# A change to a kernel

A Trainium2 kernel in raw Bass. Each change is traced through the code before it is run; then its result is given, and at the end why.

## The inputs

From the reference program:

~~~python
D_MODEL = 1024
BATCH = 1
SEQ = 1024
DEPTH = 1
DEC_BATCH = 8
DEC_SEQ = 8
PAST_LEN = 4096
PAGE_SIZE = 128
ATTN_HEADS = 4
QK_DIM = 64
V_DIM = 2 * QK_DIM
ATTN_WIDTH = ATTN_HEADS * V_DIM
QK_COLS = ATTN_HEADS * 2 * QK_DIM
ROT_DIM = QK_DIM // 4
ROPE_THETA = 500000.0
Q_BLOCK = 128
RG_WIDTH = D_MODEL - ATTN_WIDTH
RG_BLOCKS = 8
RG_BLOCK_W = RG_WIDTH // RG_BLOCKS
RG_C = 8.0
CONV_WIDTH = 4
MIX_WIDTH = ATTN_WIDTH + RG_WIDTH
IN_WIDTH = 2 * QK_COLS + ATTN_WIDTH + 2 * RG_WIDTH
PEER_HEADS = 8
PEER_KEYS = 128
PEER_EXPERTS = PEER_KEYS * PEER_KEYS
PEER_TOPK = 16
PEER_QHALF = 128
PEER_BLOCK = 128
PLE_DIM = 256
LN_EPS = 1e-5
DEEPNORM_ALPHA = (2.0 * DEPTH) ** 0.25
DEEPNORM_BETA = (8.0 * DEPTH) ** -0.25
kernel_name = 'hybrid_diffattn_rglru_peer_step'
~~~

The reference program's inputs, by name, type and shape:

~~~text
x_prompt: float32 [1, 1024, 1024]
x_sample: float32 [8, 8, 1024]
p_prompt: float32 [1, 1, 1024, 256]
p_sample: float32 [1, 8, 8, 256]
cache_k: float32 [1, 320, 128, 4, 128]
cache_v: float32 [1, 320, 128, 4, 128]
state_h: float32 [1, 8, 512]
state_conv: float32 [1, 8, 3, 512]
page_table: int32 [8, 32]
w_in: float32 [1, 1024, 2560]
lambda_q1: float32 [1, 64]
lambda_k1: float32 [1, 64]
lambda_q2: float32 [1, 64]
lambda_k2: float32 [1, 64]
subln_g: float32 [1, 128]
conv_w: float32 [1, 4, 512]
conv_b: float32 [1, 512]
rg_wa: float32 [1, 8, 64, 64]
rg_ba: float32 [1, 512]
rg_wx: float32 [1, 8, 64, 64]
rg_bx: float32 [1, 512]
rg_lambda: float32 [1, 512]
w_out: float32 [1, 1024, 1024]
ln1_g: float32 [1, 1024]
ln1_b: float32 [1, 1024]
peer_wq: float32 [1, 1024, 2048]
peer_keys: float32 [1, 8, 2, 128, 128]
peer_u: float32 [1, 16384, 1024]
peer_v: float32 [1, 16384, 1024]
ln2_g: float32 [1, 1024]
ln2_b: float32 [1, 1024]
ple_w: float32 [1, 256, 1024]
ple_gate_w: float32 [1, 1024, 1024]
ple_gate_b: float32 [1, 1024]
~~~

## The kernel

This version passes the check below. Parts that the changes do not touch are left out, as marked.

~~~python
import math
from collections import namedtuple
from contextlib import ExitStack
import concourse.bass as bass
from concourse import mybir
F32 = mybir.dt.float32
I32 = mybir.dt.int32
U32 = mybir.dt.uint32
ALU = mybir.AluOpType
BF16 = mybir.dt.bfloat16
ACT = mybir.ActivationFunctionType
AX_X = mybir.AxisListType.X
P = 128
D = 1024
KC = D // P
SEQ = 1024
NT = SEQ // P
DB, DS = 8, 8
SR = DB * DS
PAST, PAGE = 4096, 128
NPG = PAST // PAGE
H, QK, VD = 4, 64, 128
# ... lines 23 to 29 left out
PH, PK, TOPK = 8, 128, 16
NGT = 4
NDT = NT - NGT
NR = 3
NSC = 3
GB = 32
# ... lines 36 to 44 left out
        self.eng, self.sem, self.n = eng, sem, 0
# ... lines 46 to 54 left out
def rows(dram, start, n):
    return dram[bass.ds(start, n), :]
def head_of(a, h):
    return a["peer_wq"].rearrange("(k p) n -> p k n", p=P)[:, :, 2 * PK * h:2 * PK * (h + 1)]
def program(nc, a, o):
    top = ExitStack()
    def maker(ctx):
        def sb(name, shape, dt=F32):
# ... lines 63 to 66 left out
        def sem(name):
            sems.append(nc.alloc_semaphore(name=name))
            return sems[-1]
# ... lines 70 to 75 left out
    with top:
        sb, _, sem = maker(top)
# ... lines 78 to 90 left out
        hot_d = nc.dram_tensor("gate_hot", (P // GB * PK, PK * GB), F32, kind="Internal").ap()
        s_gz = sem("s_gz")
        wq = sb("wq", [P, KC, 2 * PH * PK])
        ring = [wq[:].rearrange("p k n -> p (k n)")[:, 4 * D + n * KC * 2 * PK:4 * D + (n + 1) * KC * 2 * PK]
                .rearrange("p (k c) -> p k c", k=KC) for n in range(NR)]
        s_wq = [sem(f"s_wq{n}") for n in range(NR)]
        room = wq[:].rearrange("p k n -> p (k n)")
# ... lines 98 to 102 left out
        with ExitStack() as c1:
            sb1, _, _ = maker(c1)
# ... lines 105 to 110 left out
            with ExitStack() as c2:
                sb2, _, sem2 = maker(c2)
# ... lines 113 to 134 left out
            sb1, _, sem1 = maker(c1)
# ... lines 136 to 150 left out
def constants(nc, a, maker, ident, nlam, g_row, causal, smask, cbase, hmask, sel, rgp, hba, sp4, rope, ahead):
    with ExitStack() as ctx:
        sb, ps, sem = maker(ctx)
# ... lines 154 to 158 left out
        bank = ps("c_bank")
# ... lines 160 to 167 left out
        with nc.Block() as block:
            @block.sync
            def _(sp):
# ... lines 171 to 183 left out
            def _(pool):
# ... lines 185 to 195 left out
            def _(pe):
# ... lines 197 to 201 left out
            def _(act):
# ... lines 203 to 209 left out
            def _(dve):
# ... lines 211 to 258 left out
def projection(nc, a, o, maker, ident, rgp, hba, sp4, rope, qTs, kTs, mixS, mixR, kT, qT, v_all,
               w_in, s_w, xrow, s_x, spare, ahead):
    with ExitStack() as ctx:
        sb, ps, sem = maker(ctx)
# ... lines 263 to 284 left out
        B = [ps(f"p_bank{n}") for n in range(8)]
# ... lines 286 to 296 left out
        with nc.Block() as block:
            @block.sync
            def _(sp):
# ... lines 300 to 334 left out
            def _(pool):
# ... lines 336 to 341 left out
            def _(pe):
# ... lines 343 to 432 left out
            def _(act):
# ... lines 434 to 438 left out
                def rg_tail(t, R, L, dec_t):
                    G = R // L
# ... lines 441 to 462 left out
                def evacuate(t, R, L, xr_t, v_dst, q_dst, k_dst):
# ... lines 464 to 469 left out
                    act.activation(gate[:, :, 0:R], t4(GATE, R), ACT.Copy).then_inc(s["gev"], 1)
# ... lines 471 to 475 left out
                    act.activation(qk[0:R, AW:2 * AW], B[1][0:R, :], ACT.Copy).then_inc(s["kev"], 1)
                    act.wait_ge(s["v"], t + 1)
                    act.sem_inc(s["tick"], 1)
                    act.activation(v_dst, B[2][0:R, :], ACT.Copy).then_inc(s["vev"], 1)
                    act.wait_ge(s["qTp"], t + 1)
                    act.sem_inc(s["tick"], 1)
                    act.activation(q_dst, t4(B[5], R), ACT.Copy).then_inc(s["qTev"], 1)
                    act.wait_ge(s["kTp"], t + 1)
                    act.sem_inc(s["tick"], 1)
                    act.activation(k_dst, t4(B[6], R), ACT.Copy).then_inc(s["kTev"], 1)
# ... lines 486 to 499 left out
                for n, G in enumerate((1, DB)):
# ... lines 501 to 503 left out
                    act.activation(tail[0:G * (CW - 1), 2, :], B[0][0:G * (CW - 1), :], ACT.Copy).then_inc(s["hc"], 1)
                    act.activation(tail[0:G, 3, :], B[1][0:G, :], ACT.Copy).then_inc(s["hc"], 1)
            @block.vector
            def _(dve):
# ... lines 508 to 513 left out
                def rg_tail(t, R, L, dec_t, inp_t, hb_t, y_dst):
                    G = R // L
# ... lines 516 to 543 left out
                def conv(t, R, L, xr_t, carry):
                    G = R // L
# ... lines 546 to 622 left out
def prompt_attention_mix(nc, a, maker, ident, nlam, g_row, causal, kT, qT, v_all, mixA, spare, ahead, zeros, gate_d, s_gz,
                         mixR, x1_d, w_out, g1, b1, s_wo, load_wq, x1Td):
    with ExitStack() as ctx:
        sb, ps, sem = maker(ctx)
# ... lines 627 to 632 left out
        oh = sb("oh", [P, H * NT, VD])
# ... lines 634 to 640 left out
        S = [ps(f"a_s{m}", (P, 2 * 512)) for m in range(2)]
        TB = [ps(f"a_t{n}") for n in range(2)]
        OB = [ps(f"a_o{n}") for n in range(2)]
        B = [[S[n][:, 512 * h:512 * h + 512] for h in range(2)] for n in range(2)]
        XB = OB
        ln = LayerNorm(sb, sem, "ln1", g1, b1)
        s_res = [sem(f"s_m_res{n}") for n in range(2)]
        s_st = [sem(f"s_m_st{n}") for n in range(2)]
        sx = {n: sem("s_m_" + n) for n in ("mm", "sum", "x1", "ch", "xt", "xe")}
# ... lines 650 to 657 left out
        def wait(eng, sm, value):
            if not isinstance(value, int) or value > 0:
                eng.wait_ge(sm, value)
# ... lines 661 to 668 left out
        with nc.Block() as block:
            @block.sync
            def _(sp):
                def load(g):
                    sp.dma_start(res[g % 2][:], rows(a["x_prompt"], TILES[g] * P, P)).then_inc(s_res[g % 2], 16)
# ... lines 674 to 683 left out
                for g in range(NT):
                    sp.wait_ge(sx["x1"], g + 1)
                    sp.dma_start(rows(x1_d, TILES[g] * P, P), res[g % 2][:]).then_inc(s_st[g % 2], 16)
# ... lines 687 to 691 left out
            def _(pool):
# ... lines 693 to 713 left out
            def _(pe):
                def scores(hd, i):
                    G = hd * NT + i
# ... lines 717 to 753 left out
                def half_mix(g, h, src, k0):
                    T = TILES[g]
# ... lines 756 to 777 left out
                for g in range(NT):
                    wait(pe, sx["sum"], g - 1)
# ... lines 780 to 793 left out
            def _(act):
                def exps(hd, i):
                    G = hd * NT + i
# ... lines 797 to 802 left out
                def turned(hd, k):
                    wait(act, s["o"], hd * NT + k - 1)
                    for g, js in enumerate(blocks(k)):
                        act.wait_ge(s["t"], hd * NG + groups[k] - len(blocks(k)) + g + 1)
                        act.activation(wT[k % 2][:, 4 * g:4 * g + len(js), :],
                                       TB[g][:, 0:len(js) * P].rearrange("p (j q) -> p j q", q=P),
                                       ACT.Copy).then_inc(s["te"], 1)
# ... lines 810 to 823 left out
                for g in range(NT):
                    T = TILES[g]
                    act.wait_ge(s["ot"], g + 1)
                    act.activation(mixA[:, :, T * P:T * P + P], TB[g % 2][:].rearrange("p (h t) -> p h t", h=H),
                                   ACT.Copy).then_inc(s["ote"], 1)
                def x1_turned(g):
                    for h in range(2):
                        act.wait_ge(sx["xt"], 2 * g + h + 1)
                        act.activation(x1Td[:, 4 * h:4 * h + 4, g * P:g * P + P],
                                       XB[h][:].rearrange("p (c t) -> p c t", c=4), ACT.Copy).then_inc(sx["xe"], 1)
# ... lines 834 to 838 left out
            def _(dve):
# ... lines 840 to 886 left out
                for g in range(NT):
# ... lines 888 to 896 left out
                    last.then_inc(sx["sum"], 1)
                    dve.wait_ge(sx["sum"], g + 1)
                    ln.run(dve, chx, g, P, res[n]).then_inc(sx["x1"], 1)
class LayerNorm:
    def __init__(self, sb, sem, tag, g, b):
        self.g, self.b = g, b
        self.st = sb(tag + "_st", [P, 2, 6])
        self.mv = sb(tag + "_mv", [P, 2])
        self.sd = sb(tag + "_sd", [P, 3])
        self.s_var = sem("s_" + tag + "_var")
        self.s_sd = sem("s_" + tag + "_sd")
    def deviation(self, act, n, R):
        act.wait_ge(self.s_var, n + 1)
        act.activation(self.sd[0:R, 1:2], self.sd[0:R, 0:1], ACT.Sqrt).then_inc(self.s_sd, 1)
    def run(self, dve, ch, n, R, r):
        self.spread(dve, ch, R, r)
        self.scale(dve, ch, n, R, r)
        return self.shift(dve, ch, R, r)
    def spread(self, dve, ch, R, r):
        ch.sync()
        for h in range(2):
            ch.add(dve.bn_stats(self.st[0:R, h, :], r[0:R, h * 512:h * 512 + 512]))
        ch.sync()
        ch.add(dve.bn_aggr(self.mv[0:R, :], self.st[0:R, :, :]))
        ch.sync()
        dve.tensor_scalar(self.sd[0:R, 0:1], self.mv[0:R, 1:2], EPS, None, ALU.add).then_inc(self.s_var, 1)
    def scale(self, dve, ch, n, R, r):
        dve.wait_ge(self.s_sd, n + 1)
        ch.add(dve.reciprocal(self.sd[0:R, 2:3], self.sd[0:R, 1:2]))
        ch.sync()
        ch.add(dve.tensor_scalar(r[0:R, :], r[0:R, :], self.mv[0:R, 0:1], self.sd[0:R, 2:3],
                                 ALU.subtract, ALU.mult))
        ch.sync()
        ch.add(dve.tensor_tensor(r[0:R, :], r[0:R, :], self.g[0:R, :], ALU.mult))
    def shift(self, dve, ch, R, r):
        ch.sync()
        return dve.tensor_tensor(r[0:R, :], r[0:R, :], self.b[0:R, :], ALU.add)
# ... lines 934 to 939 left out
def peer(nc, a, o, maker, ident, cbase, smask, hmask, sel, g_row, qTs, kTs, mixS, x1_d, ffn_d, gate_d, hot_d, s_gz, wq, ring, s_wq):
    NU, NV, NUD, NVD = 4, 8, 3, 8
    LAG, WEIGH = 7, 5
# ... lines 943 to 949 stand in the diff
    NG = NPG // GP
    KEYS = PAST + DS
    HS = PH * SR // P
    NSTEP = NGT * PH + HS
    NPOS = NSTEP * TOPK
    with ExitStack() as ctx:
        sb, ps, sem = maker(ctx)
        def carver(flat):
            room = [0]
# ... lines 959 to 971 left out
        v_flat = v_room.rearrange("p n d -> p (n d)")
        xb_room = sb("xb", [P, 2, D])
        xb = [xb_room[:, n, :] for n in range(2)]
        x1n = xb[1]
        facc0 = sb("facc0", [P, D])
# ... lines 977 to 985 left out
        idx_all = sb("idx_all", [P, NGT + 1, PH, TOPK], I32)
        gt_all = sb("gt_all", [P, NGT + 1, PH, TOPK])
# ... lines 988 to 992 left out
        cj = sb("cj", [P, H * DS])
        rs = sb("rs", [H * DS, 3, DB])
        ident2 = sb("ident2", [P, SR])
# ... lines 996 to 1001 stand in the diff
        carve = carver(e_room)
        sc = [carve([P, UN, 2, PK]) for n in range(2)]
        gd = carve([P, NDT, PH, TOPK])
        i12d = [carve([P, NDT, PH, TOPK]) for n in range(2)]
        i12 = carve([P, 2, UN, TOPK])
        dif, dts, ex = [carve([P, UN, TOPK]) for n in range(3)]
        om = carve([P, VD])
        x1Td = wq[:].rearrange("p k n -> p (k n)")[:, 0:4 * D].rearrange("p (k t) -> p k t", k=KC)
        carve = carver(wq[:].rearrange("p k n -> p (k n)")[:, 4 * D + NR * KC * 2 * PK:])
        S = carve([P, KEYS])
        x1T = [x1Td, v_flat[:, 0:4 * D].rearrange("p (k t) -> p k t", k=KC)]
        eq_flat = carve([P, UN * TOPK * TOPK])
        xn = [v[4], v[5], facc0[:], u[0]]
        sc2, cand = carve([P, 2, PK]), carve([P, UN, NC])
        eq = eq_flat.rearrange("p (u k c) -> p u k c", u=UN, k=TOPK)
        cand2 = eq_flat[:, 0:UN * NC].rearrange("p (u c) -> p u c", u=UN)
        osq = eq_flat[0:H * DS, 0:DB * VD].rearrange("p (b d) -> p b d", b=DB)
        Work = namedtuple("Work", "sc eq cand2 i12 dif dts ex")
        late = carver(k_room[:])
        eq_late = late([P, UN * TOPK * TOPK])
        i12_late, dif_late, dts_late, ex_late = late([P, 2, UN, TOPK]), *[late([P, UN, TOPK]) for n in range(3)]
        sc_late = qTt[1].rearrange("p m t -> p (m t)").rearrange("p (u m k) -> p u m k", u=UN, m=2)
        WORK = [Work(sc[n], eq, cand2, i12, dif, dts, ex) for n in range(2)]
        LATE = Work(sc_late, eq_late.rearrange("p (u k c) -> p u k c", u=UN, k=TOPK),
# ... lines 1026 to 1035 stand in the diff
        kTp_flat = carve([P, GP * AW])
        kTp = kTp_flat.rearrange("p (h t) -> p h t", h=H)
        late_pages = kTp_flat.rearrange("p (n d) -> p n d", n=GP)
        qst, kst = carve([P, H, H * DS]), carve([P, H, DS])
        wTs = carve([P, GP * H * DS])
        wTn = carve([DS, H * DS])
        vnew = carve([DS, AW])
        oP = carve([P, DB, VD])
# ... lines 1044 to 1050 stand in the diff
        facc = [facc0, room([P, D])]
        UT = [room([P, KC, P]) for n in range(2)]
        G = [room([P, NDT, 4, P]) for n in range(2)]
        gA = [room([P, DT]) for n in range(2)]
# ... lines 1055 to 1065 left out
        ln2 = LayerNorm(sb, sem, "ln2", g2, b2)
        B = [ps(f"e_b{n}") for n in range(8)]
        ACC, QB, TB, KB, SB_, OB = B[0:2], B[2], B[3], B[4:6], B[6], B[7]
        HOT = [B[3], B[7]]
        TQ, AQ, OQ = B[2:4], B[4:6], (B[0:2], B[6:8])
        s_u = [sem(f"s_u{n}") for n in range(NU)]
        s_v = [sem(f"s_v{n}") for n in range(NV)]
        s_ud = [sem(f"s_ud{n}") for n in range(NUD)]
# ... lines 1074 to 1080 stand in the diff
        s_pg = [sem(f"s_pg{n}") for n in range(NPB)]
        s_late = sem("s_late")
        s_in = [sem(f"s_in{n}") for n in range(3)]
        s_pr = [sem(f"s_pr{n}") for n in range(3)]
        s_st = [sem(f"s_st{n}") for n in range(3)]
        names = ("kr", "kt", "kte", "zero", "const", "xt", "xTa", "xTd", "q", "qe", "qs", "sc", "sce", "rk",
                 "tk", "dts", "ex", "pt", "pgfree", "ktp", "ktpe", "S", "Se", "qst", "sn", "mx", "sx", "cj",
                 "wt", "wte", "wn", "wne", "vn", "O", "Oe", "ch", "tick", "atick", "ptick", "stick",
                 "fs", "wo", "mm", "sum", "nsq", "nsd", "on", "ot", "x1", "xg", "xst", "xs", "gb", "w2", "x2",
                 "xSt", "xSa", "xSd", "pp", "pT", "tp", "xT", "z", "l", "zr", "lr", "tg", "y",
                 "fold", "jp", "jT", "oh1", "oh2", "oh3", "sq", "gq", "ge", "dx", "xp", "xpa", "xpd",
                 "dT", "dTe", "dA", "dge", "dW", "dO", "dadd", "gbias", "ufree", "vfree", "gg", "w")
        s = {n: sem("s_e_" + n) for n in names}
        def wait(eng, sm, value):
            if value > 0:
                eng.wait_ge(sm, value)
        def turned(bank, R):
            return bank[:].rearrange("p (c t) -> p c t", c=4)[:, :, 0:R]
        def load_xn(eng, n):
            eng.dma_start(xn[n], rows(x1_d, n * P, P)).then_inc(s_xn[n], 16)
        def x_turn_pe(pe, n):
# ... lines 1102 to 1107 stand in the diff
                    k = 4 * r + c
                    last = pe.transpose(bank[:, c * P:c * P + P], xn[n][:, k * P:k * P + P], ident[:])
                last.then_inc(s["xt"], 1)
        def x_turn_act(act, n):
            act.wait_ge(s["xt"], 2 * n + 1)
            act.activation(x1T[1][:, 0:4, n * P:n * P + P], turned(B[2], P), ACT.Copy).then_inc(s["xTa"], 1)
# ... lines 1114 to 1116 left out
        def keys_pe(pe, t):
            if t == 0:
                pe.wait_ge(s["kr"], 32)
            wait(pe, s["kte"], t - 1)
# ... lines 1121 to 1124 left out
        def keys_act(act, t):
            act.wait_ge(s["kt"], t + 1)
            act.activation(keysT[:, 4 * t:4 * t + 4, :], B[2 + t % 2][:].rearrange("p (c n) -> p c n", c=4),
# ... lines 1128 to 1134 stand in the diff
                    pe.wait_ge(s["xTa"], UN)
                    pe.wait_ge(s["xTd"], UN)
            if k == 0:
                wait(pe, s["qe"], 2 * (e - 1) + m + 1)
            last = pe.matmul(B[m][:], ring[h % NR][:, k, m * P:m * P + P], x1T[group][:, k, :],
                             start=(k == 0), stop=(k == KC - 1))
            if k == KC - 1:
                last.then_inc(s["q"], 1)
        def q_act(act, e, m):
            act.wait_ge(s["q"], 2 * e + m + 1)
# ... lines 1145 to 1161 stand in the diff
        def sample_q_act(act, b):
            act.wait_ge(s["qs"], UN * (b + 1))
            act.wait_ge(s["sc"], 2 * (NBAT - 2) + 2)
            act.activation(qTt[NBAT % 2][:, b, :], B[b][:], ACT.Copy).then_inc(s["qe"], 1)
        def score_pe(pe, e, r):
            pe.wait_ge(s["qe"], 2 * e + 2)
            wait(pe, s["sce"], 2 * e + r)
            for n in range(2):
                i = 2 * r + n
                for m in range(2):
# ... lines 1172 to 1178 stand in the diff
                            last = pe.matmul(B[2][b * SR:(b + 1) * SR, at:at + PK], qTt[e % 2][:, b, q:q + SR],
                                             keysT[:, 2 * (UN * b + i) + m, :], start=True, stop=True)
            last.then_inc(s["sc"], 1)
        def score_act(act, e, r):
# ... lines 1183 to 1185 left out
            act.activation(work(e).sc[0:R, 2 * r:2 * r + 2, :, :].rearrange("p u m k -> p (u m k)"), B[2][0:R, :],
                           ACT.Copy).then_inc(s["sce"], 1)
# ... lines 1188 to 1196 left out
        def rank_top_dve(dve, ch, e, i, m):
            R = P
            if m == 0 and i % 2 == 0:
                dve.wait_ge(s["sce"], 2 * e + i // 2 + 1)
# ... lines 1201 to 1216 left out
        def rank_place_dve(dve, ch, e):
# ... lines 1218 to 1222 left out
            dve.tensor_tensor(work(e).dts[0:R], ts[0:R], ts[0:R, :, 0:1].to_broadcast(shape), ALU.subtract).then_inc(s["dts"], 1)
# ... lines 1224 to 1235 left out
        def rank_index_dve(dve, ch, e, n):
            R = P
            shape = [R, UN, TOPK, TOPK]
            if n == 0:
                key, rule, ids, val = tposf[0:R], ALU.is_ge, first[0:R], work(e).dif[0:R]
# ... lines 1241 to 1247 stand in the diff
            ch.sync()
            ch.add(dve.tensor_tensor(work(e).eq[0:R], work(e).eq[0:R], val.unsqueeze(2).to_broadcast(shape), ALU.mult))
            ch.sync()
            ch.add(dve.tensor_reduce(dst, work(e).eq[0:R], AX_X, ALU.add))
        def rank_gate_act(act, e):
            R = P
            act.wait_ge(s["dts"], e + 1)
# ... lines 1255 to 1261 stand in the diff
                dst, ids = gd[:, :, h, :], idf[:]
# ... lines 1263 to 1269 stand in the diff
            if dense:
                ch.sync()
                ch.add(dve.tensor_scalar(slot_of[:, :, h, :], idf[:, 0:NSC, :], float(P), pcol[:], ALU.mult, ALU.add))
            dve.wait_ge(s["ex"], e + 1)
            ch.add(dve.tensor_reduce(zx[0:R, 0, :], work(e).ex[0:R], AX_X, ALU.add))
# ... lines 1275 to 1277 left out
            dve.tensor_tensor(dst, work(e).ex[0:R], zx[0:R, 1, :].unsqueeze(2).to_broadcast([R, UN, TOPK]),
                              ALU.mult).then_inc(s["tk"], 1)
        RANK_STEPS = [("top", n) for n in range(2 * UN)] + [("pairs", 0)] + [("best", n) for n in range(UN)] + [
# ... lines 1281 to 1294 left out
        LATE_G = NG + NPB
# ... lines 1296 to 1298 left out
        def page_free(sp, at, n):
# ... lines 1300 to 1302 left out
            elif n == 0:
                G = r if r < LATE_G else r + 1
                sp.wait_ge(s["pgfree"], i * NG + G - NG + 1)
        def pages(sp, i, between):
            for G in range(2 * NG):
                between(G)
                at = turn_of(i, G)
                dst, done = (late_pages, s_late) if G == LATE_G else (pg[at % NPB], s_pg[at % NPB])
                src = a["cache_k"] if G < NG else a["cache_v"]
                if G == NG:
                    wait(sp, s["O"], i)
                    sp.dma_start(vnew[:], rows(o["v_sample"], i * DS, DS)).then_inc(s["vn"], 16)
                if G == LATE_G:
                    sp.wait_ge(s["S"], i * (NG + 1) + NG)
                for n in range(GP):
# ... lines 1318 to 1321 left out
                    sp.dma_start(dst[:, n, :], src[bass.ds(page * PAGE, PAGE), :]).then_inc(done, 16)
        def page_group(pe, i, G):
# ... lines 1324 to 1327 left out
            pe.wait_ge(s_pg[at % NPB], 16 * GP * (at // NPB + 1))
            return pg[at % NPB]
        def queries_act(act, i):
            act.wait_ge(s["S"], i * (NG + 1))
# ... lines 1332 to 1337 left out
            act.activation(kst, kTs[:, :, bass.ds(i * DS, DS)], ACT.Copy).then_inc(s["qst"], 1)
# ... lines 1339 to 1345 left out
        def page_turn_act(act, i, g, n):
            c = g * GP + n
            if n == 0:
                act.wait_ge(s["S"], i * (NG + 1) + g)
                if g == 0 and i:
                    act.wait_ge(s["pgfree"], (i - 1) * NG + NPB + 1)
            act.wait_ge(s["ktp"], i * NPG + c + 1)
            act.activation(kTp[:, :, n * P:n * P + P], KB[c % 2][:].rearrange("p (h t) -> p h t", h=H),
                           ACT.Copy).then_inc(s["ktpe"], 1)
        def scores_pe(pe, i, g):
# ... lines 1356 to 1362 left out
            last.then_inc(s["S"], 1)
        def scores_act(act, i, g):
            if g == 0:
                act.wait_ge(s["O"], i)
            act.wait_ge(s["S"], i * (NG + 1) + g + 1)
            act.activation(S[:, g * GP * P:(g + 1) * GP * P], SB_[:], ACT.Copy).then_inc(s["Se"], 1)
        def new_keys_pe(pe, i):
# ... lines 1370 to 1373 left out
            last.then_inc(s["S"], 1)
        def new_keys_dve(dve, i):
            dve.wait_ge(s["S"], i * (NG + 1) + NG + 1)
            dve.tensor_tensor(S[:, PAST:KEYS], SB_[:, 0:DS], smask[:], ALU.add).then_inc(s["sn"], 1)
# ... lines 1378 to 1393 left out
        def weights_pe(pe, i, g):
            if g == 0:
# ... lines 1396 to 1398 left out
                pe.matmul(SB_[0:DS, 0:H * DS], S[:, PAST:KEYS], cj[:], start=True, stop=True).then_inc(s["wn"], 1)
# ... lines 1400 to 1405 left out
        def weights_act(act, i, g):
            if g == 0:
                act.wait_ge(s["wn"], i + 1)
                act.activation(wTn[:], SB_[0:DS, 0:H * DS], ACT.Copy).then_inc(s["wne"], 1)
            act.wait_ge(s["pgfree"], i * NG + g)
            act.wait_ge(s["wt"], i * NG + g + 1)
            act.activation(wTs[:], KB[0][:, 0:GP * H * DS], ACT.Copy).then_inc(s["wte"], 1)
        def values_pe(pe, i, g):
# ... lines 1414 to 1425 left out
            if g == NG - 1:
                pe.wait_ge(s["pgfree"], (i + 1) * NG)
                pe.sem_inc(s["O"], 1)
        def heads_dve(dve, ch, i):
            dve.wait_ge(s["O"], i + 1)
# ... lines 1431 to 1440 left out
            dve.wait_ge(s["Oe"], i + 1)
            ch.add(dve.tensor_copy(oP[:, bass.ds(i, 1), :].rearrange("p o d -> p (o d)"), om))
        WEIGHTS_AT = {20: 0, 21: 1, 23: 2, 24: 3, 26: 4, 27: 5, 29: 6, 30: 7}
# ... lines 1444 to 1469 stand in the diff
                if y % KC == KC - 1:
                    Q_DONE[e, y // KC] = x
                step += 1
            x += 1
        Q_OUT, SCORE_AT, SCORED_AT, RANK, EXP_AT = {}, {}, {}, {}, {}
        for (e, m), x in Q_DONE.items():
            Q_OUT[x + 1] = (e, m)
        for e in range(NBAT + 1):
            for r in range(2):
                x = Q_DONE[e, 1] + 2 + 2 * r if e < NBAT else S_SCORE + r
# ... lines 1480 to 1524 left out
        def attend_dve(dve, ch, i, c):
            if c == 16:
                new_keys_dve(dve, i)
            if c == 17:
                softmax_dve(dve, ch, i, 0)
# ... lines 1530 to 1536 stand in the diff
                for m in range(NSC):
                    if j == 0:
                        wait(pool, s_gs[m], 16 * TOPK * h)
                    pool.indirect_dma_start(gate_d[m].rearrange("e (t o) -> (e t) o", o=1),
# ... lines 1541 to 1548 stand in the diff
            last.then_inc(s["jp"], 1)
        def split_act(act):
            act.wait_ge(s["jp"], 1)
            act.activation(jT[:, 0:3, :], B[3][:, 0:3 * P].rearrange("p (n t) -> p n t", n=3), ACT.Copy).then_inc(s["jT"], 1)
            act.activation(jT[:, 3, :], B[3][:, 2 * P:3 * P], ACT.Copy, scale=-1.0).then_inc(s["jT"], 1)
        def col(n, q, t):
            return jT[:, n, 4 * q + t:4 * q + t + 1]
        def quad_dve(dve, q):
            if q == 0:
                dve.wait_ge(s["jT"], 2)
            wait(dve, s["gq"], q - NOH + 1)
            shape = [P, 4, PK]
            dve.tensor_tensor(oh[q % NOH][0], iota[:].unsqueeze(1).to_broadcast(shape),
                              jT[:, 0, 4 * q:4 * q + 4].unsqueeze(2).to_broadcast(shape), ALU.is_equal).then_inc(s["oh1"], 1)
# ... lines 1563 to 1566 left out
        def quad_hot_act(act, q):
            if q == 0:
                act.wait_ge(s["jT"], 2)
            wait(act, s["oh3"], q)
            for t in range(2):
                last = act.activation(sqb[:, t, :], iota[:], ACT.Square, bias=col(1, q, 2 + t), scale=-1.0)
            last.then_inc(s["sq"], 1)
            wait(act, s["gq"], q - NOH + 1)
            act.wait_ge(s["sq"], q + 1)
            for t in range(2):
# ... lines 1577 to 1605 stand in the diff
                last = pe.matmul(KB[b][0:H * DS, :], sel[:], oP[:, 4 * b:4 * b + 4, :].rearrange("p b d -> p (b d)"),
                                 start=True, stop=True)
            last.then_inc(s["fold"], 1)
# ... lines 1609 to 1633 left out
        def mix_turn_dve(dve):
            dve.wait_ge(s["ot"], 1)
            dve.tensor_copy(mixS[:, 0:H, :].rearrange("p h (b q) -> p h b q", b=DB),
                            SB_[:, 0:DB * H * DS].rearrange("p (b h q) -> p h b q", b=DB, h=H)).then_inc(s["sum"], 1)
        def mix_pe(pe):
            pe.wait_ge(s["sum"], 1)
            pe.wait_ge(s["wo"], 16 * KC)
            mix_matmul(pe, KB, mixS, w_out, SR).then_inc(s["mm"], 1)
        def mix_dve(dve, ch):
# ... lines 1643 to 1649 left out
            ln.run(dve, ch, 0, SR, x1n).then_inc(s["xst"], 1)
# ... lines 1651 to 1657 left out
        def sample_turn_act(act):
            act.wait_ge(s["xSt"], 1)
            act.wait_ge(s["mm"], 1)
            act.activation(x1S[:, 0:4, :], turned(KB[0], SR), ACT.Copy).then_inc(s["xSa"], 1)
        def sample_turn_dve(dve):
            dve.wait_ge(s["xSt"], 2)
            dve.tensor_copy(x1S[:, 4:8, :], turned(KB[1], SR)).then_inc(s["xSd"], 1)
        def first_pe(pe, x):
# ... lines 1666 to 1683 left out
            for q in QUAD_AT.get(x, ()):
                quad_pe(pe, q)
        def refill(act, f):
            act.dma_start(ring[f % NR], head_of(a, (f + NR) % PH)).then_inc(s_wq[f % NR], 16)
        def first_act(act, x):
            for n in X_TURN_AT.get(x, ()):
                x_turn_act(act, n)
            for n in KEY_TURN_AT.get(x, ()):
                keys_act(act, n)
# ... lines 1693 to 1705 stand in the diff
                score_act(act, *SCORED_AT[x])
            for e in EXP_AT.get(x, ()):
                rank_gate_act(act, e)
            if x == SPLIT:
                split_act(act)
            step = {O_NORM: norm_act, O_MIX + 1: lambda act: ln.deviation(act, 0, SR), S_TURN: sample_turn_act}.get(x)
            if step:
                step(act)
            if x == SPLIT + 1:
                for q in MADE_AT[x]:
# ... lines 1716 to 1743 left out
        def load_u(sp, c):
            wait(sp, s["dT"], 2 * (c - NUD) + 2)
            src = a["peer_u"].rearrange("(p c) d -> p c d", c=PK)[:, c, :]
            sp.dma_start(Ud[c % NUD], src).then_inc(s_ud[c % NUD], 16)
        def load_v(sp, c):
            wait(sp, s["dO"], 2 * NDT * (c // 4 - 1))
            src = a["peer_v"].rearrange("(p c) d -> p c d", c=PK)[:, c, :]
            sp.dma_start(Vd[c % NVD], src).then_inc(s_vd[c % NVD], 16)
# ... lines 1752 to 1759 stand in the diff
            for m in range(NSC):
                if n == 0:
                    sp.wait_ge(s_gs[m], 16 * PH * TOPK)
                src = gate_d[m].rearrange("(p c) t -> p c t", c=PK)[:, 4 * n:4 * n + 4, :]
# ... lines 1764 to 1772 left out
        def dense_turn_act(act, c):
            wait(act, s["dA"], c - 1)
            for r in range(2):
                act.wait_ge(s["dT"], 2 * c + r + 1)
                act.activation(UT[c % 2][:, 4 * r:4 * r + 4, :], TQ[r][:].rearrange("p (k e) -> p k e", k=4),
                               ACT.Copy).then_inc(s["dTe"], 1)
# ... lines 1779 to 1814 left out
        def dense_add_dve(dve, n, m):
            i = n * NDT + m
            for b in range(2):
# ... lines 1818 to 1820 left out
                if i == 0 and b == 0:
                    dve.wait_ge(s["tk"], NBAT + 1)
# ... lines 1823 to 1860 left out
        def gather_pool(pool, x):
            if x < NPOS:
# ... lines 1863 to 1865 left out
                if x == NGT * PH * TOPK:
                    pool.wait_ge(s["tk"], NBAT + 1)
# ... lines 1868 to 1890 left out
        def gates_dve(dve, k):
            t, h = gather_tile(k)
            if k == NGT * PH:
                dve.wait_ge(s["tk"], NBAT + 1)
# ... lines 1895 to 1898 left out
        def weigh_dve(dve, y):
# ... lines 1900 to 1902 left out
            dst = facc[t % 2][:]
            dve.wait_ge(s_v[y % NV], 16 * (y // NV + 1))
            if k % PH == 0 and j == 0:
                wait(dve, s_fst[t % 2], 16 * (t // 2))
                dve.tensor_scalar(dst, v[y % NV], w, None, ALU.mult).then_inc(s["vfree"], 1)
# ... lines 1908 to 1911 left out
        def load_x(sp, t):
            wait(sp, s["ufree"], TOPK * PH * (t - 1))
            if t < NGT:
                sp.dma_start(xb[t % 2][:], rows(x1_d, t * P, P)).then_inc(s_xb[t % 2], 16)
            else:
                for h in range(2):
                    sp.dma_start(xb[t % 2][h * SR:(h + 1) * SR, :], rows(x1_d, SEQ, SR)).then_inc(s_xb[t % 2], 16)
        def store_f(sp, t):
            sp.wait_ge(s["vfree"], TOPK * PH * (t + 1))
            sp.dma_start(rows(ffn_d, t * P, P), facc[t % 2][:]).then_inc(s_fst[t % 2], 16)
# ... lines 1922 to 1930 left out
        def out_load(sp, q):
# ... lines 1932 to 1935 left out
            sp.dma_start(row(q)[0:R, :], rows(x1_d, T * P, R)).then_inc(s_in[n], 16)
            if T < NGT - 1:
# ... lines 1938 to 1940 left out
                sp.dma_start(f[n][0:R, :], rows(ffn_d, T * P, R)).then_inc(s_in[n], 16)
        def out_load_p(sp, q):
# ... lines 1943 to 1947 left out
            sp.dma_start(pr[n][0:R, :], rows(src, at, R)).then_inc(s_pr[n], 16)
        def out_store(sp, q):
            T, n = ORDER[q], q % 3
            R = rows_at(q)
            dst, at = (o["y_prompt"], T * P) if T < NT else (o["y_sample"], 0)
            sp.wait_ge(s["y"], q + 1)
            sp.dma_start(rows(dst, at, R), f[n][0:R, :]).then_inc(s_st[n], 16)
# ... lines 1955 to 1968 left out
        def out_turn_act(act, q):
# ... lines 1970 to 1973 left out
            for h in range(2):
                act.wait_ge(s["tp"], 2 * q + h + 1)
                act.activation(x2T[q % 2][:, 4 * h:4 * h + 4, 0:R], turned(XB[h], R), ACT.Copy).then_inc(s["xT"], 1)
# ... lines 1977 to 1985 left out
        def out_turn_p_act(act, q):
# ... lines 1987 to 1989 left out
            act.activation(prT[:, :, 0:R], PB[:, 0:PC * P].rearrange("p (c t) -> p c t", c=PC)[:, :, 0:R],
                           ACT.Copy).then_inc(s["pT"], 1)
# ... lines 1992 to 2022 left out
        def first_sum_dve(dve, ch):
            T = ORDER[0]
            dve.wait_ge(s["vfree"], NGT * PH * TOPK)
# ... lines 2026 to 2075 left out
        with nc.Block() as block:
            @block.sync
            def _(sp):
# ... lines 2079 to 2092 left out
                sp.wait_ge(s["O"], DB)
                sp.dma_start(x1n[0:SR, :], a["x_sample"]).then_inc(s["x1"], 16)
                sp.dma_start(ln.g[0:SR, :], a["ln1_g"].to_broadcast([SR, D])).then_inc(s["xg"], 16)
                sp.dma_start(ln.b[0:SR, :], a["ln1_b"].to_broadcast([SR, D])).then_inc(s["xg"], 16)
# ... lines 2097 to 2102 left out
                sp.dma_start(rows(x1_d, SEQ, SR), x1n[0:SR, :]).then_inc(s["xs"], 16)
                sp.wait_ge(s["xs"], 16)
                sp.wait_ge(s["qs"], PH)
# ... lines 2106 to 2114 left out
            def _(pool):
# ... lines 2116 to 2123 left out
            def _(pe):
# ... lines 2125 to 2127 left out
            def _(act):
# ... lines 2129 to 2132 left out
            def _(dve):
# ... lines 2134 to 2147 left out
        with nc.Block() as block:
            @block.sync
            def _(sp):
                for x in range(NCH):
                    slot_sp(sp, x)
                    if x == 16:
                        sp.wait_ge(s["tk"], NBAT + 1)
# ... lines 2155 to 2183 left out
            def _(pool):
# ... lines 2185 to 2187 left out
            def _(pe):
# ... lines 2189 to 2210 left out
            def _(act):
# ... lines 2212 to 2240 left out
            def _(dve):
# ... lines 2242 to 2321 left out
    for name, shape, _ in _OUTS:
# ... lines 2323 to 2326 left out
~~~

## The check

Each version is built for the chip and then run in the instruction-level simulator with its race detector on. The run must end, and the outputs must be finite and agree with the reference within bounds. A version can fail by a data race, a semaphore race, a deadlock, NaN or inf, wrong values, a read of memory that it has not written, or a refusal by the build. The simulator fills memory that was never written with NaN and refuses most reads of bytes that still belong to an earlier tile.

## Change 1, to the kernel above

~~~diff
--- before.py
+++ after.py
@@ -943,7 +943,7 @@
     DT = NDT * P
     NCH = PK
     NGR = NCH // 4
-    UN, NOH, NPB = 4, 2, 4
+    UN, NOH, NPB, NRX = 4, 2, 4, 2
     NC = 4 * TOPK + (TOPK - 4) * 4
     NBAT = 2 * PH
     GP = 4
@@ -996,6 +996,11 @@
         pcol = sb("pcol", [P, 1])
         idf = sb("idf", [P, UN, TOPK])
         slot_of = sb("slot_of", [P, NSC, PH, TOPK], I32)
+        BATCH = [(0, 0)]
+        for h in range(1, PH):
+            BATCH += [(h, 0), (h - 1, 1)]
+        BATCH += [(PH - 1, 1), (None, None)]
+        DENSE_AT = [BATCH.index((h, 0)) for h in range(PH)]
         carve = carver(k_room)
         keysT = carve([P, 2 * PH, PK])
         qTt = [carve([P, 2, DT]) for n in range(2)]
@@ -1026,10 +1031,10 @@
                     eq_late[:, 0:UN * NC].rearrange("p (u c) -> p u c", u=UN), i12_late, dif_late, dts_late, ex_late)
         def work(e):
             return LATE if e == NBAT else WORK[e % 2]
-        jT = S[:, 0:4 * P].rearrange("p (n t) -> p n t", n=4)
-        sqb = S[:, 4 * P:6 * P].rearrange("p (t e) -> p t e", t=2)
+        jT = facc0[:, 0:4 * P].rearrange("p (n t) -> p n t", n=4)
+        sqb = facc0[:, 4 * P:6 * P].rearrange("p (t e) -> p t e", t=2)
         oh = [[u[n][:, m * 512:m * 512 + 512].rearrange("p (t e) -> p t e", t=4) for m in range(2)] for n in range(NOH)]
-        gst = [v_flat[:, n * PK * GB:(n + 1) * PK * GB] for n in (1, 0)]
+        gst = v_flat[:, PK * GB:2 * PK * GB]
         carve = carver(w_room)
         pg = [carve([P, GP, AW]) for n in range(2)] + [
             room.rearrange("p n d -> p (n d)").rearrange("p (g d) -> p g d", g=GP) for room in (u_room[:, NOH:, :], xb_room)]
@@ -1044,7 +1049,7 @@
         oS = oP[0:H * DS]
         w_out = w_room.rearrange("p (k n) -> p k n", k=KC)
         x1S = w_room[:, 0:KC * SR].rearrange("p (k t) -> p k t", k=KC)
-        ln = LayerNorm(sb, sem, "ln1s", xb[0], facc0)
+        ln = LayerNorm(sb, sem, "ln1s", xb[0], u[2])
         room = wq[:].rearrange("p k n -> p (k n)")
         room = carver(room[:, 4 * D:])
         Ud = [room([P, D]) for n in range(NUD)]
@@ -1074,7 +1079,12 @@
         s_vd = [sem(f"s_vd{n}") for n in range(NVD)]
         s_g = [sem(f"s_g{n}") for n in range(2)]
         s_gs = [sem(f"s_gs{n}") for n in range(NSC)]
-        s_gst = [sem(f"s_gst{n}") for n in range(2)]
+        s_gst = sem("s_gst")
+        s_wx = [sem(f"s_wx{n}") for n in range(NRX)]
+        ringS = [(ring[(PH + h) % NR], s_wq[(PH + h) % NR], 16 * ((PH + h) // NR + 1)) for h in range(NR)]
+        ringX = [v_flat[:, n * 2 * D:(n + 1) * 2 * D].rearrange("p (k c) -> p k c", k=KC) for n in range(NRX)]
+        ringS += [(ringX[n], s_wx[n], 16) for n in range(NRX)]
+        ringS += [(room, done, count + 16) for room, done, count in ringS[:PH - NR - NRX]]
         s_xn = [sem(f"s_xn{n}") for n in range(UN)]
         s_xb = [sem(f"s_xb{n}") for n in range(2)]
         s_fst = [sem(f"s_fst{n}") for n in range(2)]
@@ -1102,6 +1112,7 @@
             pe.wait_ge(s_xn[n], 16)
             if n == 0:
                 pe.wait_ge(s["kte"], 4)
+                pe.wait_ge(s["sce"], 2)
             for r, (bank, done) in enumerate(((B[2], "xTa"), (B[3], "xTd"))):
                 wait(pe, s[done], n)
                 for c in range(4):
@@ -1128,7 +1139,7 @@
                            ACT.Copy).then_inc(s["kte"], 1)
         def q_pe(pe, e, y):
             m, k = y // KC, y % KC
-            h, group = e // 2, e % 2
+            h, group = BATCH[e]
             if y == 0:
                 pe.wait_ge(s_wq[h % NR], 16 * (h // NR + 1))
                 if group:
@@ -1145,17 +1156,18 @@
             wait(act, s["sc"], 2 * (e - 2) + 2)
             act.activation(qTt[e % 2][:, m, :], B[m][:], ACT.Copy).then_inc(s["qe"], 1)
         def sample_q_pe(pe, h, m):
-            w, b = PH + h, h // UN
+            b = h // UN
+            room, done, count = ringS[h]
             if h == 0 and m == 0:
                 pe.wait_ge(s["xSa"], 1)
                 pe.wait_ge(s["xSd"], 1)
             if m == 0:
-                pe.wait_ge(s_wq[w % NR], 16 * (w // NR + 1))
+                pe.wait_ge(done, count)
             if h % UN == 0 and m == 0:
                 pe.wait_ge(s["qe"], 2 * (NBAT - 1) + b + 1)
             at = (h % UN * 2 + m) * SR
             for k in range(KC):
-                last = pe.matmul(B[b][:, at:at + SR], ring[w % NR][:, k, m * P:m * P + P], x1S[:, k, :],
+                last = pe.matmul(B[b][:, at:at + SR], room[:, k, m * P:m * P + P], x1S[:, k, :],
                                  start=(k == 0), stop=(k == KC - 1))
             if m == 1:
                 last.then_inc(s["qs"], 1)
@@ -1172,7 +1184,7 @@
                     at = (2 * n + m) * PK
                     if e < NBAT:
                         last = pe.matmul(B[2][:, at:at + PK], qTt[e % 2][:, m, i * P:i * P + P],
-                                         keysT[:, 2 * (e // 2) + m, :], start=True, stop=True)
+                                         keysT[:, 2 * BATCH[e][0] + m, :], start=True, stop=True)
                     else:
                         for b in range(2):
                             q = (2 * i + m) * SR
@@ -1241,7 +1253,8 @@
             else:
                 key = bitsf[0:R, 2, :].rearrange("p (u k) -> p u k", u=UN)
                 rule, ids, val = ALU.is_equal, iota[0:R, 0:TOPK], tif[0:R, :, 1, :]
-            dst = i12d[n][:, :, e // 2, :] if e < NBAT and e % 2 == 0 else work(e).i12[0:R, n]
+            h, group = BATCH[e]
+            dst = i12d[n][:, :, h, :] if group == 0 else work(e).i12[0:R, n]
             ch.sync()
             ch.add(dve.tensor_tensor(work(e).eq[0:R], key.unsqueeze(3).to_broadcast(shape),
                                      ids.unsqueeze(1).unsqueeze(1).to_broadcast(shape), rule))
@@ -1255,7 +1268,7 @@
             act.activation(work(e).ex[0:R], work(e).dts[0:R], ACT.Exp).then_inc(s["ex"], 1)
         def rank_gate_dve(dve, ch, e):
             R = P
-            h, group = e // 2, e % 2
+            h, group = BATCH[e]
             if e == NBAT:
                 dst, ids = gt_all[:, NGT, 0:UN, :], idx_all[:, NGT, 0:UN, :]
             elif group == 0:
@@ -1263,7 +1276,7 @@
             else:
                 dst, ids = gt_all[:, 0:NGT, h, :], idx_all[:, 0:NGT, h, :]
             ch.sync()
-            dense = e < NBAT and group == 0
+            dense = group == 0
             pair = [i12d[n][:, :, h, :] if dense else work(e).i12[0:R, n] for n in range(2)]
             ch.add(dve.scalar_tensor_tensor(out=ids, in0=pair[0], scalar=float(PK), in1=pair[1],
                                             op0=ALU.mult, op1=ALU.add))
@@ -1444,26 +1457,30 @@
         VALUES_AT = {21: 0, 22: 1, 24: 2, 25: 3, 27: 4, 28: 5, 30: 6, 31: 7}
         SEQ_SLOTS = 32
         MIXED = DB * SEQ_SLOTS
-        KEY_TURN_AT = {3: (0, 1), 4: (2, 3)}
-        X_TURN_AT = {5: (0, 1), 6: (2, 3)}
+        KEY_TURN_AT = {2: (0, 1), 3: (2, 3)}
+        X_TURN_AT = {9: (0, 1), 10: (2, 3)}
         Q_FIRST = 0
         FOLD, O_NORM, O_TURN, O_MIX, S_TURN = MIXED + 1, MIXED + 2, MIXED + 3, MIXED + 6, MIXED + 8
-        SPLIT, NQUAD = MIXED, P // 4
-        QUAD_AT, q = {}, 0
+        SPLIT, NQUAD = (DB - 1) * SEQ_SLOTS + 14, P // 4
+        QUAD_AT, q, x = {}, 0, SPLIT + 3
         while q < NQUAD:
-            x = max(QUAD_AT, default=MIXED + 1) + 1
-            n = min(3 if x <= MIXED + 8 else 2, NQUAD - q)
-            QUAD_AT[x] = range(q, q + n)
-            q += n
+            c = x % SEQ_SLOTS
+            n = int(c >= 20 or c in (17, 19)) if x < MIXED else 0 if x == MIXED else 2
+            n = min(n, NQUAD - q)
+            if n:
+                QUAD_AT[x] = range(q, q + n)
+                q += n
+            x += 1
+        QE = sum(len(qs) for x, qs in QUAD_AT.items() if x <= FOLD)
         MADE_AT = {x: [q + 2 for q in qs if q + 2 < NQUAD] for x, qs in QUAD_AT.items()}
-        MADE_AT[MIXED + 1] = [0, 1]
+        MADE_AT[SPLIT + 1] = [0, 1]
         S_Q = S_TURN + 1
         S_SCORE = S_Q + 9
         Q_AT, Q_DONE = {}, {}
         x, step = Q_FIRST, 0
         while step < NBAT * 2 * KC:
             c = x % SEQ_SLOTS
-            n = 3 if x < 5 or 16 <= c < 20 else 0 if c % 8 == 7 or c in (3, 11, 27) or x == 6 else 1
+            n = 8 if x < 2 else 0 if x < 8 else 3 if 16 <= c < 20 else 0 if c % 8 == 7 or c in (3, 11, 27) else 1
             for _ in range(min(n, NBAT * 2 * KC - step)):
                 e, y = step // (2 * KC), step % (2 * KC)
                 Q_AT.setdefault(x, []).append((e, y))
@@ -1530,7 +1547,7 @@
             if c == 19:
                 softmax_dve(dve, ch, i, 1)
         def scatter_pool(pool, h):
-            pool.wait_ge(s["tk"], 2 * h + 1)
+            pool.wait_ge(s["tk"], DENSE_AT[h] + 1)
             if h == 0:
                 pool.wait_ge(s_gz, 16 * NSC * PK * P // (2 * D))
             for j in range(TOPK):
@@ -1541,8 +1558,7 @@
                                             bass.IndirectOffsetOnAxis(ap=slot_of[:, m, h, j:j + 1], axis=0),
                                             gd[:, m, h, j:j + 1], None, compute_op=ALU.add).then_inc(s_gs[m], 16)
         def split_pe(pe):
-            pe.wait_ge(s["tk"], 2 * (PH - 1) + 1)
-            pe.wait_ge(s["O"], DB)
+            pe.wait_ge(s["tk"], DENSE_AT[PH - 1] + 1)
             pe.wait_ge(s["xTd"], UN)
             for n, src in enumerate((i12d[0][:, NSC, :, :], i12d[1][:, NSC, :, :], gd[:, NSC, :, :])):
                 last = pe.transpose(B[3][:, n * P:n * P + P], src.rearrange("p h k -> p (h k)"), ident[:])
@@ -1577,29 +1593,30 @@
                 last = act.activation(oh[q % NOH][1][:, 2 + t, :], sqb[:, t, :], ACT.Relu,
                                       bias=col(2, q, 2 + t), scale=col(3, q, 2 + t))
             last.then_inc(s["oh3"], 1)
+        def hot_bank(q):
+            return HOT[0] if q < QE else HOT[(q - QE) % 2]
         def quad_pe(pe, q):
             for name in ("oh1", "oh2", "oh3"):
                 pe.wait_ge(s[name], q + 1)
             if q == 0:
                 pe.wait_ge(s["jT"], 2)
-            wait(pe, s["ge"], q - 1)
-            if q == 1:
+            wait(pe, s["ge"], q if q <= QE else q - 1)
+            if q == QE + 1:
                 pe.wait_ge(s["Oe"], DB)
             for t in range(4):
-                last = pe.matmul(HOT[q % 2][:].rearrange("p (e t) -> p t e", t=4)[:, t, :], oh[q % NOH][0][:, t, :],
+                last = pe.matmul(hot_bank(q)[:].rearrange("p (e t) -> p t e", t=4)[:, t, :], oh[q % NOH][0][:, t, :],
                                  oh[q % NOH][1][:, t, :], start=True, stop=True)
             last.then_inc(s["gq"], 1)
         def quad_act(act, q):
             b, n = q // (GB // 4), q % (GB // 4)
             if n == 0:
-                act.wait_ge(s["qe"], 2 * NBAT)
-                wait(act, s_gst[b % 2], 16 * (b // 2))
+                wait(act, s_gst, 16 * b)
             act.wait_ge(s["gq"], q + 1)
-            dst = gst[b % 2].rearrange("p (e t) -> p e t", t=GB)[:, :, 4 * n:4 * n + 4]
-            act.activation(dst, HOT[q % 2][:].rearrange("p (e t) -> p e t", t=4), ACT.Copy).then_inc(s["ge"], 1)
+            dst = gst.rearrange("p (e t) -> p e t", t=GB)[:, :, 4 * n:4 * n + 4]
+            act.activation(dst, hot_bank(q)[:].rearrange("p (e t) -> p e t", t=4), ACT.Copy).then_inc(s["ge"], 1)
             if n == GB // 4 - 1:
                 act.wait_ge(s["ge"], q + 1)
-                act.dma_start(rows(hot_d, b * PK, PK), gst[b % 2]).then_inc(s_gst[b % 2], 16)
+                act.dma_start(rows(hot_d, b * PK, PK), gst).then_inc(s_gst, 16)
         def fold_pe(pe):
             pe.wait_ge(s["Oe"], DB + 1)
             for b in range(2):
@@ -1693,13 +1710,18 @@
             if x in Q_OUT:
                 e, m = Q_OUT[x]
                 q_act(act, e, m)
-                if e % 2 and m:
-                    refill(act, e // 2)
+                h, group = BATCH[e]
+                if group == 1 and m:
+                    refill(act, h)
+                if (e, m) == (NBAT - 1, 1):
+                    for n in range(NRX):
+                        act.dma_start(ringX[n], head_of(a, NR + n)).then_inc(s_wx[n], 16)
             if x < MIXED:
                 attend_act(act, x // SEQ_SLOTS, x % SEQ_SLOTS)
-            if S_Q <= x < S_Q + PH - NR:
+            if S_Q <= x < S_Q + PH - NR - NRX:
                 act.wait_ge(s["qs"], x - S_Q + 1)
-                refill(act, PH + x - S_Q)
+                room, done, _ = ringS[x - S_Q]
+                act.dma_start(room, head_of(a, NR + NRX + x - S_Q)).then_inc(done, 16)
             if x in (S_Q + UN, S_Q + 2 * UN):
                 sample_q_act(act, (x - S_Q) // UN - 1)
             if x in SCORED_AT:
@@ -1752,8 +1774,7 @@
         def load_g(sp, n):
             wait(sp, s["dW"], 4 * (n - 1))
             if n == 0:
-                for b in range(2):
-                    sp.wait_ge(s_gst[b], 16 * P // GB // 2)
+                sp.wait_ge(s_gst, 16 * P // GB)
             src = hot_d.rearrange("(b p) (c t) -> p b c t", p=PK, t=GB)[:, :, 4 * n:4 * n + 4, :]
             dst = G[n % 2][:, NSC, :, :].rearrange("p c t -> p (c t)").rearrange("p (b c t) -> p b c t", c=4, t=GB)
             sp.dma_start(dst, src).then_inc(s_g[n % 2], 16)
~~~

### Trace

1. Hunks in order.
- `NRX = 2` added.
- `BATCH`, `DENSE_AT`: new batch order.
- `jT`, `sqb` move from `S` to `facc0`; `gst` becomes one buffer, `v_flat[4096:8192]`.
- `ln` bias moves from `facc0` to `u[2]`.
- One `s_gst`; new `s_wx`, `ringX` (`v_flat[0:4096]`) and `ringS`.
- `x_turn_pe`: extra wait `sce >= 2`.
- `q_pe`, `score_pe`, `rank_index_dve`, `rank_gate_dve`: (h, group) from `BATCH`.
- `sample_q_pe` reads `ringS`.
- Schedules: `KEY_TURN_AT` 2,3; `X_TURN_AT` 9,10; `SPLIT`; `QUAD_AT`; Q counts.
- `scatter_pool`, `split_pe`: waits on `DENSE_AT`; the `O` wait goes.
- `hot_bank`, `quad_pe`, `quad_act`: banks B[3], B[7] and the single `gst`.
- `first_act`: refills; `load_g`: one wait.

2. `BATCH` by hand: e=0 (0,0), 1 (1,0), 2 (0,1), 3 (2,0), ..., 13 (7,0), 14 (6,1), 15 (7,1), 16 (None,None). That is 17 entries for `NBAT + 1`. `DENSE_AT` = 0,1,3,5,...,13. For e=16, `group == 0` is False, so `dense` is False and `dst` falls to `work(e).i12`. Closed.

3. Weight ring: does (h,0) find its head? Slot h%3 is refilled with head h+3 after (h,1), at index 2h+2 (h<7). Head h+3 is first used at index 2h+5. The refill stands behind `q_act(e, 1)`, which waits `q >= 2e+2`, so both groups of head h have been read. Closed.

4. `ringS` counts. h=0: slot 2, 16*(8//3+1)=48; slot 2 gets heads 2, 5 and then 0 from refill 5, so 48 is right. h=1: slot 0, 64, from heads 0, 3, 6, 1. h=2: slot 1, 64, from heads 1, 4, 7, 2. h=3,4: `ringX` with heads 3,4 and `s_wx` 16. h=5..7: the first three rooms at count+16, loaded with `head_of(a, 5 + n)` after `qs >= n+1`. The heads match, and one DMA at a time stands on each semaphore. Closed.

5. `ringX` covers `x1T[1]`. It is loaded after `q_act` of (15,1), so `q >= 32` and the last read of `x1T[1]` is complete. `gst` (4096 to 8191) is disjoint from it and covers `xn[0]`, `xn[1]`. Those reads precede `xTd >= 4`, then `split_pe`, `jp`, and ACT. The removed `qe` wait protected the lower half, which `gst` no longer uses. Closed.

6. `facc0` for `jT`: earlier it was `xn[2]`, also closed by `xTd`. `ln.b` in `u[2]`: this is the third page buffer, and SP loads it after `O >= DB`, when the pages have been consumed. Closed.

7. Quads. `SPLIT` = 7*32+14 = 238. `QUAD_AT` starts at 241: c=17, 19 and 20..31 give 14 before 256; 256 gives 0; 257 gives 2. So `QE` = 16. q=1: B[3], `ge >= 1`. q=16: B[3], `ge >= 16`. q=17: B[7], `ge >= 16` and `Oe >= DB`. q=18: B[3], `ge >= 17`. Each bank has been evacuated before reuse. `gst`: q=8 waits `s_gst >= 16`; `load_g` waits 64 for four blocks. Closed.

8. `split_pe` waits `tk >= 14`. The Q steps reach 43 after sequence 0 and 33 per later sequence, so e=13 ends at x=209 and e=15 at x=240. The rank placement lines are left out, so whether DVE issues batch 13 in time is not settled by the print.

9. Early schedule. The Q line gives `n = 8 if x < 2`, so x=0 finishes (0,0) and x=1 finishes (0,1): `Q_DONE[0, 1] = 1`. Then `x = Q_DONE[e, 1] + 2 + 2 * r` puts scores of batch 0 at x=3 and x=5. Formerly 15 steps were done by x=4 and the sixteenth at x=5, so the first score stood at x=7, after the key turns (3,4) and the x turns (5,6). Now keys 2 and 3 turn at x=3 and the x turns come at 9 and 10.

10. Banks: `keys_act` reads `B[2 + t % 2]`, so t=0 and t=2 use B[2]. `score_pe` writes `B[2]`. Question: does anything order the score (0,0) write after `keys_act(2)` has read B[2]? `score_pe` is printed whole up to the matmuls: `pe.wait_ge(s["qe"], 2 * e + 2)` and `wait(pe, s["sce"], 2 * e + r)`, here `qe >= 2` and no wait. No `kte` is waited there.

11. What does `qe >= 2` imply? `Q_OUT[2] = (0, 1)`, so ACT issues that copy at x=2, after `keys_act(0)` and `keys_act(1)`. `keys_act(2)` is at x=3, later in ACT's queue. So `qe` reaches 2 with `keys_act(2)` still to come. The old code was covered: its x=7 score came after `x_turn_pe(0)` with `pe.wait_ge(s["kte"], 4)`, and its `qe >= 2` came from ACT's slot 6, after the x turns there.

12. Does `keys_pe(3)` help? Its wait is `kte >= t - 1` = 2, covering t=0 and t=1 only. That orders the reads of keysT[0], keysT[1] for batch 0 if the key turns precede the score in `first_pe`, but the B[2] read of t=2 needs `kte >= 3`. `x_turn_pe(0)` has `kte >= 4` and the new `sce >= 2`, but now at x=9, six slots after the score.

13. The order inside `first_pe` is left out; both orders are tried. Keys first: `keys_pe(2)` fills B[2], `keys_pe(3)` fills B[3], and the score matmuls then write B[2] while ACT may still be reading it. Score first: score (0,0) fills B[2], then `keys_pe(2)`, waiting only `kte >= 1`, overwrites it before ACT's `score_act` has read it. Neither order has a closing wait. The Q steps are 0 for 2 <= x < 8, so `q_pe` adds none. Attention pages use KB = B[4:6]; whether a left-out attention wait reaches past `keys_act(2)` cannot be seen, but for it to order the pair it would have to depend on ACT work of slot 3 or later.

14. Consequence: the Trainium skill's PSUM page says that a TensorE write and a ScalarE read on one bank and quadrant at the same time is a collision, and that the hardware does not arbitrate. TensorE and ScalarE have separate streams ordered only by semaphores, so the race detector has an unordered write and read pair on B[2]. The values would also be bad (keysT 8..11 or batch 0 scores), but the unordered access comes first.

15. Weighing: the ring counts, `ringX`, `gst` and the hot banks close. The fault is in the moved schedule: score (0,0) at x=3 and key turn t=2 at x=3 share B[2], and the only `kte >= 4` wait has moved behind the score. It is met in the first slots, before any risk around `SPLIT`. The remaining doubt is a left-out guard in `first_pe`, or an unseen adjustment of the score slots. The forecast is a data race on PSUM bank B[2].

Verdict before the run: it fails with a data race (chance of passing: 22 in 100).

### Result

The version failed with a data race.

~~~text
PsumBankConflict: PSUM bank conflict (core 0): PE WRITE(e_b2) and the earlier Activation READ(e_b2) both use PSUM bank 2, partitions 0-31, and nothing orders them: the earlier instruction is Activation instruction #463 and engine PE is only synchronized with Activation instructions through #462.
Prior Instruction I-16942 : ACT Activation wait:S[s_e_kt]>=3 out=[dt.float32@k_room_set+1024:[[4096, 128], [1, 512]]] in=[dt.float32@e_b2_set:[[512, 128], [1, 512]], 0, 1, 0] func=ActivationFunctionType.Copy  update:S[s_e_kte]++1
Current Instruction I-13130 :  PE Matmult wait:S[s_e_qe]>=2 out=[dt.float32@e_b2_set:[[512, 128], [1, 128]]] in=[dt.float32@k_room_set:[[4096, 128], [1, 128]], dt.float32@k_room_set+2048:[[4096, 128], [1, 128]]] start_tensor_calc=True stop_tensor_calc=True tile_size=(128, 128) tile_position=(0, 0) 
~~~

## Trying a fix

Steps 10 to 13 found this. The PE WRITE(e_b2) waiting qe >= 2 is score_pe(0, 0); the Activation READ waiting kt >= 3 is keys_act(2), instruction #463, and PE is ordered only through #462. That score must wait for the third kte.

~~~diff
--- before.py
+++ after.py
@@ -1177,4 +1177,6 @@
             act.activation(qTt[NBAT % 2][:, b, :], B[b][:], ACT.Copy).then_inc(s["qe"], 1)
         def score_pe(pe, e, r):
+            if e == 0 and r == 0:
+                pe.wait_ge(s["kte"], 3)
             pe.wait_ge(s["qe"], 2 * e + 2)
             wait(pe, s["sce"], 2 * e + r)
~~~

The ACT read that waits kt >= 3 preceded this score in the run, so keys_pe(2) stands ahead of it in PE's queue; kte can reach 3 without anything behind the score, and no cycle opens. Batch 1 scores are ordered by qe >= 4, behind the x turns in ACT's queue. keys_act(3) uses B[3], guarded by kte >= 4. The remaining risk is a later fault around SPLIT or the unprinted rank schedule. Chance of passing: 76 in 100.

The patched version passed the check.

The run confirms that `pe.wait_ge(s["kte"], 3)` before score (0, 0) cures the fault; the patched version was not run on a chip. The count is exact: it covers the B[2] reads of key turns 0 and 2, and the `kte` >= 4 before the x turns still guards B[3]. The only overlap it forbids is that of the score's write with ACT's reads of B[2] up to key turn 2, which the bank does not allow. The new batch order, slots and buffers stay, and the printed lines show no second place to mend.

## Why change 1 failed

The deciding rule is the Trainium skill's PSUM page: a TensorE write and a ScalarE read of one bank and quadrant must be ordered, and overlap raises an error and corrupts data. A chip would be exposed likewise (not run). In the original kernel the score stood behind the x turns, whose `pe.wait_ge(s["kte"], 4)` covered every key turn. Its `qe` >= 2 covered them as well, because ACT signalled the second `qe` in slot 6, after the key turns in slots 3 and 4. The change removed both covers. It moved the x turns to 9 and 10, and by doing the first 16 Q steps in slots 0 and 1 it moved the second `qe` to ACT's slot 2, ahead of key turn 2 in slot 3, and the score to slot 3.

The trace in hindsight. The forecast was right, and by the real cause. Steps 9 to 12 decided it, and recounted they agree with the code. The step totals 43 and 33, the slots 209 and 240, and `QE` = 16 also hold.

Step 13 tried both orders inside `first_pe` because those lines are left out. The message settles it: the key turn's read is the earlier access, and no hidden guard exists. Step 8 stayed open on left-out lines; the patched version keeps that schedule and passes the check.

To carry over. When a schedule moves PSUM users to other slots, list for each shared bank the wait that ordered the old neighbours, and check that it still stands before the new first writer; a wait inside a step that moved later no longer protects what now runs ahead of it, and a count signalled by a step that moved earlier no longer covers the reads that now stand behind that step.
